# A change to a kernel

A Trainium2 kernel in raw Bass. Each change is traced through the code before it is run; then its result is given, and at the end why.

## The inputs

From the reference program:

~~~python
D_MODEL = 1024
BATCH = 1
SEQ = 512
DEPTH = 1
EPS = 1e-6
SGU_CHUNK = 128
SGU_GROUPS = 8
SGU_WIDTH = D_MODEL
SGU_GROUP_DIM = SGU_WIDTH // SGU_GROUPS
GLA_HEADS = 4
GLA_DK = D_MODEL // 2
GLA_DV = D_MODEL
GLA_HEAD_DK = GLA_DK // GLA_HEADS
GLA_HEAD_DV = GLA_DV // GLA_HEADS
GLA_LOWRANK = 16
GLA_GATE_NORMALIZER = 16.0
GLA_CHUNK = 64
D_FF = -(-(8 * D_MODEL) // (3 * 256)) * 256
IN_SIZES = (SGU_WIDTH, SGU_WIDTH, GLA_DK, GLA_DK, GLA_DV, GLA_DV, GLA_LOWRANK, D_MODEL, D_MODEL)
IN_COLS = 2 * SGU_WIDTH + 2 * GLA_DK + 2 * GLA_DV + GLA_LOWRANK + 2 * D_MODEL
kernel_name = "hybrid_gmlp_gla_gated_merge"
_drawn_inputs = setup_inputs
def setup_inputs(seed: int = 0) -> dict:
    key = jax.random.key(seed)
    ks = jax.random.split(key, 24)
    L = DEPTH
    nrm = jax.random.normal
    def dense(k, fan_in, fan_out):
        return nrm(k, (L, fan_in, fan_out), jnp.float32) * fan_in ** -0.5
    def gain(k, d):
        return 1.0 + 0.05 * nrm(k, (L, d), jnp.float32)
    return {
        "x": nrm(ks[0], (BATCH, SEQ, D_MODEL), jnp.float32),
        "norm1_w": gain(ks[1], D_MODEL),
        "w_in": dense(ks[2], D_MODEL, IN_COLS),
        "b_in": 0.02 * nrm(ks[3], (L, IN_COLS), jnp.float32),
        "sgu_ln_w": gain(ks[4], SGU_WIDTH),
        "sgu_ln_b": 0.02 * nrm(ks[5], (L, SGU_WIDTH), jnp.float32),
        "sgu_w": 0.5 * SGU_CHUNK ** -0.5 * nrm(ks[6], (L, SGU_GROUPS, SGU_CHUNK, SGU_CHUNK), jnp.float32),
        "sgu_b": 1.0 + 0.1 * nrm(ks[7], (L, SGU_GROUPS, SGU_CHUNK), jnp.float32),
        "w_gk2": dense(ks[8], GLA_LOWRANK, GLA_DK),
        "b_gk": 0.1 * nrm(ks[9], (L, GLA_DK), jnp.float32),
        "gla_norm_w": gain(ks[10], GLA_HEAD_DV),
        "w_branch_a": dense(ks[11], SGU_WIDTH, D_MODEL),
        "w_branch_b": dense(ks[12], GLA_DV, D_MODEL),
        "w_out": dense(ks[13], D_MODEL, D_MODEL),
        "norm2_w": gain(ks[14], D_MODEL),
        "w_ffn_gate": dense(ks[15], D_MODEL, D_FF),
        "w_ffn_up": dense(ks[16], D_MODEL, D_FF),
        "w_ffn_down": dense(ks[17], D_FF, D_MODEL),
        "final_norm_w": 1.0 + 0.05 * nrm(ks[18], (D_MODEL,), jnp.float32),
    }
def setup_inputs(seed=0):
    import zlib
    import numpy as np
    out = dict(_drawn_inputs(seed))
    spreads = {}
    factors = {'b_in': 3.514,
     'sgu_ln_w': 8.0,
     'sgu_ln_b': 38.011,
     'b_gk': 4.032,
     'gla_norm_w': 3.379,
     'sgu_b': 2.785,
     'norm2_w': 2.834}
    for name, (base, spread) in spreads.items():
        noise = np.random.default_rng([zlib.crc32(name.encode()), seed]).standard_normal(out[name].shape)
        drawn = base * np.exp(spread * noise) if base else spread * noise
        out[name] = __import__('jax').numpy.asarray(drawn.astype(out[name].dtype))
    for name, factor in factors.items():
        out[name] = (out[name] * factor).astype(out[name].dtype)
    return out
~~~

## The kernel

This version passes the check below. Parts that the changes do not touch are left out, as marked.

~~~python
from contextlib import ExitStack
import numpy as np
import concourse.bass as bass
from concourse import mybir
ALU = mybir.AluOpType
ACT = mybir.ActivationFunctionType
F32 = mybir.dt.float32
F32R = mybir.dt.float32r
BF16 = mybir.dt.bfloat16
U8 = mybir.dt.uint8
P = 128
SEQ = 512
D = 1024
TT = SEQ // P
KD = D // P
HEADS = 4
DK = 128
DV = 256
CHUNK = 64
NCH = SEQ // CHUNK
GROUPS = 8
LOWRANK = 16
DFF = 2816
KF = DFF // P
EPS = 1e-6
GATE_NORM = 16.0
KV_BANKS = (2, 3, 4, 5)
BLK = 2048
HALF = 512
C_U, C_V, C_Q, C_K, C_VG, C_R, C_LR, C_GA, C_GB = 0, 1024, 2048, 2560, 3072, 4096, 5120, 5136, 6160
B_VG = 0
B_QK = 8
B_RU = 12
B_MERGE = 20
B_OUT = 36
B_FFN = 40
FFN_IT = DFF // 256
B_DOWN = B_FFN + 2 * FFN_IT
DOWN_BLKS = KF // 2
N_BLKS = B_DOWN + DOWN_BLKS
K_QK, K_LR, K_R, K_U, K_GA, K_GB, K_BGK, K_GN, K_N1, K_N2, K_END = 0, 8, 9, 17, 25, 33, 41, 45, 47, 55, 63
WARM_UP = 17
KB = 1024
BASE = 16512
def build(nc, x, x_t, wstream, w_lr, cols, vbias, lnw, lnb, sgub, sgu_wt, w_gk2, ident_d, causal_d, finalw, out):
    with ExitStack() as ctx:
        def sb(name, kb, shape, dtype=F32):
            return nc.alloc_sbuf_tensor_at(name, shape, dtype, offset=BASE + int(kb * KB))
        def sem(name):
            return ctx.enter_context(nc.semaphore(name))
        raw = [sb(f"raw{s}", 8 * s, [P, BLK]) for s in range(2)]
        w_hi = [sb(f"w_hi{s}", 16 + 8 * s, [P, BLK], F32R) for s in range(2)]
        w_lo = [sb(f"w_lo{s}", 32 + 8 * s, [P, BLK], F32R) for s in range(2)]
        xt_hi = sb("xt_hi", 48, [P, KD, SEQ], F32R)
        xt_lo = sb("xt_lo", 64, [P, KD, SEQ], F32R)
# ... lines 56 to 62 left out
        ya_lo = sb("ya_lo", 96, [P, KD, SEQ], F32R)
        h = sb("h", 80, [P, TT, D])
        hn = sb("hn", 96, [P, 2, D])
        fw = sb("fw", 108, [P, D])
        xn_in = sb("xn_in", 112, [P, TT, D])
        vbias_bc = sb("vbias_bc", 128, [P, 2, D])
        lnw_bc = sb("lnw_bc", 136, [P, D])
        lnb_bc = sb("lnb_bc", 140, [P, D])
# ... lines 71 to 75 left out
        qk = sb("qk", 144, [P, 2 * HEADS, SEQ])
        yb_hi = sb("yb_hi", 144, [P, KD, SEQ], F32R)
        yb_lo = sb("yb_lo", 160, [P, KD, SEQ], F32R)
        htmp = [sb(f"htmp{s}", 144 + 4 * s, [P, 2, 4, P]) for s in range(2)]
        sq_junk0 = sb("sq_junk0", 190, [P, D])
        sq_junk = sb("sq_junk", 160, [P, D])
        sq_junk2 = sb("sq_junk2", 176, [P, D])
        g = sb("g", 160, [P, HEADS, SEQ])
        cum = sb("cum", 168, [P, NCH, CHUNK])
        rest = sb("rest", 170, [P, NCH, CHUNK])
        expb = sb("expb", 172, [P, NCH, CHUNK])
        ah = [sb(f"ah{s}", 160 + 4 * s, [P, 2, SEQ], F32R) for s in range(2)]
        al = [sb(f"al{s}", 168 + 4 * s, [P, 2, SEQ], F32R) for s in range(2)]
        ken = sb("ken", 176, [P, TT, P])
        osq = sb("osq", 176, [P, SEQ])
        sct = sb("sct", 178, [P, TT, P])
# ... lines 92 to 102 left out
        sg_b = sb("sg_b", 180, [P, 2, SEQ])
        prod_a = sb("prod_a", 184, [P, 2, SEQ])
        prod_b = sb("prod_b", 188, [P, 2, SEQ])
        sil = sb("sil", 176, [P, 2, SEQ])
        sgub_bc = sb("sgub_bc", 197, [P, GROUPS, P])
        swt = sb("swt", 201, [P, GROUPS, P])
        ident = sb("ident", 205, [P, P])
# ... lines 110 to 120 left out
        causal_f = sb("causal_f", 194.5, [P, P])
        bnst = sb("bnst", 194, [P, TT, 2, 6])
        bnag = sb("bnag", 194.25, [P, TT, 2])
        bank = [ctx.enter_context(nc.psum_tensor(f"bank{b}", [P, HALF], F32)) for b in range(8)]
        raw_landed = [sem(f"raw_landed{s}") for s in range(2)]
        first_half_low, second_half_low = sem("first_half_low"), sem("second_half_low")
        hi_ready, lo_ready, block_used = sem("hi_ready"), sem("lo_ready"), sem("block_used")
        x_landed = [sem(f"x_landed{t}") for t in range(TT)]
        xt_landed = [sem(f"xt_landed{q}") for q in range(4)]
# ... lines 130 to 132 left out
        h_landed, fw_landed, lr_landed = sem("h_landed"), sem("fw_landed"), sem("lr_landed")
# ... lines 134 to 140 left out
        turned, turned_w, xt_hi_ready, xt_ready = sem("turned"), sem("turned_w"), sem("xt_hi_ready"), sem("xt_ready")
# ... lines 142 to 160 left out
            sem("branch_done"), sem("branch_free"), sem("prod_ready"), sem("msum_ready"), sem("mg_hi_ready"))
        gate_done, up_done, sil_ready, act_ready = sem("gate_done"), sem("up_done"), sem("sil_ready"), sem("act_ready")
        ah_ready, al_ready = sem("ah_ready"), sem("al_ready")
        first_ms_ready = sem("first_ms_ready")
        h0_low = sem("h0_low")
        y_ready, y_stored = sem("y_ready"), sem("y_stored")
        block = ctx.enter_context(nc.Block())
        def wk(t, s):
            return t[s][:, :].rearrange("p (k n) -> p k n", k=KD)
# ... lines 170 to 172 left out
        def _(sp):
# ... lines 174 to 181 left out
            for t in range(2):
                sp.dma_start(xn_in[:, t, :], x[t * P:(t + 1) * P, :]).then_inc(x_landed[t], 16)
            sp.wait_ge(block0_low, 1)
            with sp.Fori(1, N_BLKS // 2) as i:
                for s in range(2):
                    sp.wait_ge(hi_ready, i * 2 + (s - 1))
                    sp.wait_ge(lo_ready, i * 2 + (s - 1))
                    sp.dma_start(raw[s][:, :], wstream[bass.ds(i * 2 + s, 1)].rearrange("a p n -> (a p) n")
                                 ).then_inc(raw_landed[s], 16)
            sp.wait_ge(hi_ready, N_BLKS - 2)
            sp.wait_ge(lo_ready, N_BLKS - 2)
            sp.dma_start(raw[0][:, :], wstream[N_BLKS - 1]).then_inc(raw_landed[0], 16)
            for t in range(TT - 1):
                sp.wait_ge(y_ready, 2 * t + 2)
                sp.dma_start(out[t * P:(t + 1) * P, :], h[:, t, :]).then_inc(y_stored, 16)
            for hf in range(2):
                sp.wait_ge(y_ready, 2 * TT - 1 + hf)
# ... lines 199 to 202 left out
        def _(pool):
            def low(b, s, landed):
                pool.wait_ge(raw_landed[s], landed)
                pool.wait_ge(hi_ready, b + 1)
                pool.tensor_tensor(w_lo[s][:, :], raw[s][:, :], w_hi[s][:, :], ALU.subtract).then_inc(lo_ready, 1)
            def low_shared(b, s, landed):
                pool.wait_ge(raw_landed[s], landed)
                pool.wait_ge(hi_ready, b + 1)
                pool.tensor_tensor(w_lo[s][:, 0:D], raw[s][:, 0:D], w_hi[s][:, 0:D], ALU.subtract
                                   ).then_inc(first_half_low, 1)
                pool.wait_ge(first_half_low, 1)
                pool.wait_ge(second_half_low, 1)
                pool.sem_inc(lo_ready, 1)
            pool.wait_ge(raw_landed[0], 16)
            pool.wait_ge(hi_ready, 1)
            pool.tensor_tensor(w_lo[0][:, D:BLK], raw[0][:, D:BLK], w_hi[0][:, D:BLK], ALU.subtract).then_inc(lo_ready, 1)
            low(1, 1, 16)
            pool.wait_ge(swt_landed, 16)
# ... lines 221 to 225 left out
            low(B_FFN, 0, 8 * B_FFN + 16)
            for hf in range(2):
                pool.wait_ge(xt_hi_ready, 4 + hf + 1)
                pool.tensor_tensor(xt_lo[:, 4 * hf:4 * hf + 4, 0:P], htmp[0][:, hf],
                                   xt_hi[:, 4 * hf:4 * hf + 4, 0:P], ALU.subtract).then_inc(h0_low, 1)
            low(B_FFN + 1, 1, 8 * B_FFN + 16)
            low_shared(B_FFN + 2, 0, 8 * (B_FFN + 4))
            low(B_FFN + 3, 1, 8 * (B_FFN + 4))
            with pool.Fori(B_FFN // 2 + 2, N_BLKS // 2) as i:
                for s in range(2):
                    low(i * 2 + s, s, i * 16 + 16)
            low(N_BLKS - 1, 0, 16 * (N_BLKS // 2 + 1))
        @block.scalar
        def _(a):
# ... lines 240 to 244 left out
            def high2(b, s, used, n):
                a.wait_ge(used, n)
                high(b, s, (b - s) * 8 + 16)
            def stats(src, t, junk, n0):
                a.activation(junk[:, :], src, ACT.Square, accum_out=ms[:, t:t + 1]).then_inc(sq_sum, 1)
                a.wait_ge(sq_sum, n0 + t + 1)
                a.activation(sd[:, t:t + 1], ms[:, t:t + 1], ACT.Sqrt, bias=eps, scale=1.0 / D).then_inc(sd_ready, 1)
            def split_turned(tmp, t):
                for hf in range(2):
                    a.wait_ge(turned_w, 2 * t + hf + 1)
                    a.activation(xt_hi[:, 4 * hf:4 * hf + 4, t * P:(t + 1) * P], tmp[:, hf], ACT.Copy
                                 ).then_inc(xt_hi_ready, 1)
            def x_high(q):
                a.wait_ge(weighed, 2 * q + 2)
                a.activation(xw_hi[:, 2 * q:2 * q + 2, :], xw[:, 2 * q:2 * q + 2, :], ACT.Copy).then_inc(xw_hi_ready, 1)
            x_high(0)
            a.wait_ge(first_half_landed, 16)
# ... lines 262 to 372 left out
                                 ).then_inc(mg_hi_ready, 1)
            a.wait_ge(branch_done, 2 * KD)
            a.dma_start(h[:, :, :], x.rearrange("(t p) n -> p t n", p=P)).then_inc(h_landed, 16)
            a.dma_start(fw[:, :], finalw.partition_broadcast(P)).then_inc(fw_landed, 16)
            for j in range(3):
                high2(B_OUT + 2 + j, j % 2, block_used, 6 + j + 1)
            a.activation(warm[0], eps, ACT.Sqrt)
            def stats_h(t):
                a.wait_ge(acc_free, 24 + 2 * t + 2)
                stats(h[:, t, :], t, sq_junk, TT)
            def normalise_h(t):
                a.wait_ge(rstd_ready, TT + t + 1)
                if t >= 2:
                    a.wait_ge(turned, 2 * (t - 1))
                a.activation(hn[:, t % 2, :], h[:, t, :], ACT.Identity, scale=rstd[:, t:t + 1]).then_inc(norm_ready, 1)
            stats_h(0)
            normalise_h(0)
            stats_h(1)
            normalise_h(1)
            split_turned(htmp[0], 0)
            split_turned(htmp[1], 1)
            high2(B_FFN + 1, 1, acc_done, 24)
            stats_h(2)
            normalise_h(2)
            stats_h(3)
            normalise_h(3)
            split_turned(htmp[0], 2)
            split_turned(htmp[1], 3)
            def gates(i, first=False):
                for t in range(2):
                    a.wait_ge(gate_done, i * 2 + (t + 1))
                    if not first:
                        a.wait_ge(act_ready, i * 2 + (t - 1))
                    a.activation(sil[:, t, :], bank[t][:, :], ACT.Silu).then_inc(sil_ready, 1)
                high2(i * 2 + (B_FFN + 2), 0, gate_done, i * 2 + 2)
                high2(i * 2 + (B_FFN + 3), 1, up_done, i * 2 + 2)
            def act_high(m, s):
                a.activation(ah[s][:, :, :], act[:, bass.ds(m * 2, 2), :], ACT.Copy).then_inc(ah_ready, 1)
            gates(0, True)
            a.wait_ge(act_ready, 2)
            act_high(0, 0)
            with a.Fori(1, FFN_IT) as i:
                gates(i)
            act_high(1, 1)
            high2(B_DOWN + 2, 0, block_used, 9 + 1)
            a.wait_ge(act_ready, KF)
            act_high(2, 0)
            with a.Fori(0, 4) as i:
                for s in range(2):
# ... lines 422 to 437 left out
        def _(v):
# ... lines 439 to 441 left out
            v.wait_ge(keep_set, 1)
            v.memset(keep[:, :].rearrange("p (c t) -> p c t", t=CHUNK)[:, :, 0:1], 0.0).then_inc(keep_set, 1)
            v.wait_ge(par_landed, 16)
            def weigh_turned(tmp, t):
                for hf in range(2):
                    n = 2 * t + hf
                    v.wait_ge(turned, n + 1)
                    if t == 2:
                        v.wait_ge(h0_low, hf + 1)
                    elif t == 3:
                        v.wait_ge(xt_ready, 4 + hf + 1)
                    w = par[:, K_N2 + 4 * hf:K_N2 + 4 * hf + 4].unsqueeze(2).broadcast_to([P, 4, P])
                    v.tensor_tensor(tmp[:, hf], bank[2 * t + hf][:, :].rearrange("p (k t) -> p k t", k=4), w, ALU.mult
                                    ).then_inc(turned_w, 1)
            def low_turned(tmp, t):
                for hf in range(2):
                    v.wait_ge(xt_hi_ready, 4 + 2 * t + hf + 1)
                    v.tensor_tensor(xt_lo[:, 4 * hf:4 * hf + 4, t * P:(t + 1) * P], tmp[:, hf],
                                    xt_hi[:, 4 * hf:4 * hf + 4, t * P:(t + 1) * P], ALU.subtract).then_inc(xt_ready, 1)
            def low_second_half(b, s, landed):
                v.wait_ge(raw_landed[s], landed)
                v.wait_ge(hi_ready, b + 1)
                v.tensor_tensor(w_lo[s][:, D:BLK], raw[s][:, D:BLK], w_hi[s][:, D:BLK], ALU.subtract
                                ).then_inc(second_half_low, 1)
            for q in range(4):
                v.wait_ge(xt_landed[q], 16)
                for k in (2 * q, 2 * q + 1):
# ... lines 469 to 625 left out
            def residual(t, n0):
                for hf in range(2):
                    v.wait_ge(acc_done, n0 + 2 * t + hf + 1)
                    hs = h[:, t, hf * HALF:(hf + 1) * HALF]
                    v.tensor_tensor(hs, bank[2 * t + hf][:, :], hs, ALU.add).then_inc(acc_free, 1)
            v.wait_ge(h_landed, 16)
            def rstd_h(t):
                v.wait_ge(sd_ready, TT + t + 1)
                v.reciprocal(rstd[:, t:t + 1], sd[:, t:t + 1]).then_inc(rstd_ready, 1)
            residual(0, 16)
            rstd_h(0)
            residual(1, 16)
            rstd_h(1)
            weigh_turned(htmp[0], 0)
            residual(2, 16)
            weigh_turned(htmp[1], 1)
            low_turned(htmp[1], 1)
            rstd_h(2)
            residual(3, 16)
            rstd_h(3)
            weigh_turned(htmp[0], 2)
            low_turned(htmp[0], 2)
            weigh_turned(htmp[1], 3)
            low_turned(htmp[1], 3)
            def gated(i):
                for t in range(2):
                    v.wait_ge(sil_ready, i * 2 + (t + 1))
                    v.wait_ge(up_done, i * 2 + (t + 1))
                    v.tensor_tensor(act[:, bass.ds(i * 2 + t, 1), :], bank[2 + t][:, :].unsqueeze(1),
                                    sil[:, t:t + 1, :], ALU.mult).then_inc(act_ready, 1)
            def act_low(m, s):
                v.wait_ge(ah_ready, m + 1)
                v.tensor_tensor(al[s][:, :, :], act[:, bass.ds(m * 2, 2), :], ah[s][:, :, :], ALU.subtract
                                ).then_inc(al_ready, 1)
            low_second_half(B_FFN + 2, 0, 8 * (B_FFN + 4))
            gated(0)
            act_low(0, 0)
            with v.Fori(1, FFN_IT) as i:
                gated(i)
            act_low(1, 1)
            act_low(2, 0)
            with v.Fori(0, 4) as i:
                for s in range(2):
                    act_low(i * 2 + (3 + s), 1 - s)
# ... lines 670 to 687 left out
        def _(pe):
# ... lines 689 to 695 left out
            def arrived(b):
                pe.wait_ge(hi_ready, b + 1)
                pe.wait_ge(lo_ready, b + 1)
            def tile_T(dst, wh, wl, t, rh, rl, ts=slice(0, SEQ)):
                cs = slice(t * P, (t + 1) * P)
                for k in range(KD):
                    pe.matmul(dst, wh[:, k, cs], rh[:, k, ts], start=(k == 0), stop=False)
                    pe.matmul(dst, wh[:, k, cs], rl[:, k, ts], start=False, stop=False)
                    last = pe.matmul(dst, wl[:, k, cs], rh[:, k, ts], start=False, stop=(k == KD - 1))
                return last
            def block_N(s, lh, ll, first, last, before=None, between=None, order=range(TT)):
                wh, wl = wn(w_hi, s), wn(w_lo, s)
                for t in order:
                    if before is not None:
                        before(t)
                    for hf in range(2):
                        cs = slice(hf * HALF, (hf + 1) * HALF)
                        for k in range(2):
                            ts = slice(t * P, (t + 1) * P)
                            dst = bank[2 * t + hf][:, :]
                            pe.matmul(dst, lh[:, k, ts], wh[:, k, cs], start=(first and k == 0), stop=False)
                            pe.matmul(dst, lh[:, k, ts], wl[:, k, cs], start=False, stop=False)
                            mm = pe.matmul(dst, ll[:, k, ts], wh[:, k, cs], start=False, stop=(last and k == 1))
                        if last:
                            mm.then_inc(acc_done, 1)
                        if between is not None and hf == 0:
                            between(t)
                if not last:
                    mm.then_inc(block_used, 1)
# ... lines 725 to 755 left out
                def free(t):
                    if b == 4:
                        pe.wait_ge(acc_free, 8 + 2 * t + 2)
                        if t == 0:
                            pe.wait_ge(row_ready, 1)
# ... lines 761 to 886 left out
                tile_T(bank[t][:, s1], wk(w_hi, 0), wk(w_lo, 0), t, xt_hi, xt_lo, s1).then_inc(gate_done, 1)
            for t in range(2):
                tile_T(bank[2 + t][:, s1], wk(w_hi, 1), wk(w_lo, 1), t, xt_hi, xt_lo, s1).then_inc(up_done, 1)
            with pe.Fori(1, FFN_IT) as i:
                arrived(i * 2 + B_FFN)
                for t in range(2):
                    pe.wait_ge(sil_ready, i * 2 + (t - 1))
                    tile_T(bank[t][:, :], wk(w_hi, 0), wk(w_lo, 0), t, xt_hi, xt_lo).then_inc(gate_done, 1)
                arrived(i * 2 + (B_FFN + 1))
                for t in range(2):
                    pe.wait_ge(act_ready, i * 2 + (t - 1))
                    tile_T(bank[2 + t][:, :], wk(w_hi, 1), wk(w_lo, 1), t, xt_hi, xt_lo).then_inc(up_done, 1)
            def down(m, s, first=False, last=False):
                arrived(m + B_DOWN)
                pe.wait_ge(al_ready, m + 1)
                def free(t):
                    if first and t == 0:
                        pe.wait_ge(sil_ready, KF)
                    if first and t == 1:
                        pe.wait_ge(act_ready, KF)
                block_N(s, ah[s], al[s], first, last, free)
            down(0, 0, first=True)
            with pe.Fori(0, 4) as i:
# ... lines 910 to 913 left out
def _t_block(w, c0):
    return w[:, c0:c0 + 256].reshape(KD, P, 256).transpose(1, 0, 2).reshape(P, BLK)
# ... lines 916 to 928 left out
def kernel(x, norm1_w, w_in, b_in, sgu_ln_w, sgu_ln_b, sgu_w, sgu_b, w_gk2, b_gk, gla_norm_w,
# ... lines 930 to 970 left out
    aps = {k: nc.dram_tensor(k, a.shape, mybir.dt.from_np(a.dtype), kind="ExternalInput").ap() for k, a in arrays.items()}
    aps["out"] = nc.dram_tensor("out", (SEQ, D), F32, kind="ExternalOutput").ap()
# ... lines 973 to 976 left out
~~~

## The check

Each version is built for the chip and then run in the instruction-level simulator with its race detector on. The run must end, and the outputs must be finite and agree with the reference within bounds. A version can fail by a data race, a semaphore race, a deadlock, NaN or inf, wrong values, a read of memory that it has not written, or a refusal by the build. The simulator fills memory that was never written with NaN and refuses most reads of bytes that still belong to an earlier tile.

## Change 1, to the kernel above

~~~diff
--- before.py
+++ after.py
@@ -35,9 +35,12 @@
 B_OUT = 36
 B_FFN = 40
 FFN_IT = DFF // 256
-B_DOWN = B_FFN + 2 * FFN_IT
+PAIRS = FFN_IT - 1
+HT = SEQ // 2
 DOWN_BLKS = KF // 2
+B_DOWN = B_FFN + 2
 N_BLKS = B_DOWN + DOWN_BLKS
+SKIPPED = 2 * PAIRS
 K_QK, K_LR, K_R, K_U, K_GA, K_GB, K_BGK, K_GN, K_N1, K_N2, K_END = 0, 8, 9, 17, 25, 33, 41, 45, 47, 55, 63
 WARM_UP = 17
 KB = 1024
@@ -63,7 +66,12 @@
         ya_lo = sb("ya_lo", 96, [P, KD, SEQ], F32R)
         h = sb("h", 80, [P, TT, D])
         hn = sb("hn", 96, [P, 2, D])
+        cq = sb("cq", 96, [P, 4, 2, HT])
+        silp = sb("silp", 104, [P, 4, HT])
         fw = sb("fw", 108, [P, D])
+        p1 = sb("p1", 108, [P, 2 * HT])
+        u2 = sb("u2", 110, [P, 2 * HT])
+        u3 = sb("u3", 205, [P, 2 * HT])
         xn_in = sb("xn_in", 112, [P, TT, D])
         vbias_bc = sb("vbias_bc", 128, [P, 2, D])
         lnw_bc = sb("lnw_bc", 136, [P, D])
@@ -76,7 +84,14 @@
         qk = sb("qk", 144, [P, 2 * HEADS, SEQ])
         yb_hi = sb("yb_hi", 144, [P, KD, SEQ], F32R)
         yb_lo = sb("yb_lo", 160, [P, KD, SEQ], F32R)
-        htmp = [sb(f"htmp{s}", 144 + 4 * s, [P, 2, 4, P]) for s in range(2)]
+        hx = sb("hx", 140, [P, KD, SEQ])
+        tf = [sb(f"tf{n}", 124 + 4 * n, [P, 4, HT]) for n in range(4)]
+        tb_hi = [sb(f"tb_hi{n}", 156 + 8 * n, [P, 4, HT], F32R) for n in range(3)]
+        tb_lo = [sb(f"tb_lo{n}", 160 + 8 * n, [P, 4, HT], F32R) for n in range(3)]
+        wp = sb("wp", 0, [P, 2, KD, 2 * P])
+        SLOT = {"A11": 181, "S1": 189, "S2": 197, "S3": 16, "A12": 32, "A22": 24, "S4": 40}
+        op_hi = {n: sb(f"{n}_hi", kb, [P, 2, 4, P], F32R) for n, kb in SLOT.items()}
+        op_lo = {n: sb(f"{n}_lo", kb + 4, [P, 2, 4, P], F32R) for n, kb in SLOT.items()}
         sq_junk0 = sb("sq_junk0", 190, [P, D])
         sq_junk = sb("sq_junk", 160, [P, D])
         sq_junk2 = sb("sq_junk2", 176, [P, D])
@@ -84,8 +99,8 @@
         cum = sb("cum", 168, [P, NCH, CHUNK])
         rest = sb("rest", 170, [P, NCH, CHUNK])
         expb = sb("expb", 172, [P, NCH, CHUNK])
-        ah = [sb(f"ah{s}", 160 + 4 * s, [P, 2, SEQ], F32R) for s in range(2)]
-        al = [sb(f"al{s}", 168 + 4 * s, [P, 2, SEQ], F32R) for s in range(2)]
+        ah = [sb(f"ah{s}", 181 + 4 * s, [P, 2, SEQ], F32R) for s in range(2)]
+        al = [sb(f"al{s}", 189 + 4 * s, [P, 2, SEQ], F32R) for s in range(2)]
         ken = sb("ken", 176, [P, TT, P])
         osq = sb("osq", 176, [P, SEQ])
         sct = sb("sct", 178, [P, TT, P])
@@ -103,7 +118,7 @@
         sg_b = sb("sg_b", 180, [P, 2, SEQ])
         prod_a = sb("prod_a", 184, [P, 2, SEQ])
         prod_b = sb("prod_b", 188, [P, 2, SEQ])
-        sil = sb("sil", 176, [P, 2, SEQ])
+        sil = sb("sil", 104, [P, 2, SEQ])
         sgub_bc = sb("sgub_bc", 197, [P, GROUPS, P])
         swt = sb("swt", 201, [P, GROUPS, P])
         ident = sb("ident", 205, [P, P])
@@ -121,9 +136,11 @@
         causal_f = sb("causal_f", 194.5, [P, P])
         bnst = sb("bnst", 194, [P, TT, 2, 6])
         bnag = sb("bnag", 194.25, [P, TT, 2])
-        bank = [ctx.enter_context(nc.psum_tensor(f"bank{b}", [P, HALF], F32)) for b in range(8)]
+        acc = ctx.enter_context(nc.psum_tensor("acc", [P, 8, HALF], F32))
+        bank = [acc[:, b, :] for b in range(8)]
+        chain = acc[:, 4:6, :].rearrange("p a (k n) -> p a k n", k=4)
+        diff = acc[:, 6:8, :].rearrange("p a (k n) -> p a k n", k=4)
         raw_landed = [sem(f"raw_landed{s}") for s in range(2)]
-        first_half_low, second_half_low = sem("first_half_low"), sem("second_half_low")
         hi_ready, lo_ready, block_used = sem("hi_ready"), sem("lo_ready"), sem("block_used")
         x_landed = [sem(f"x_landed{t}") for t in range(TT)]
         xt_landed = [sem(f"xt_landed{q}") for q in range(4)]
@@ -161,6 +178,11 @@
             sem("branch_done"), sem("branch_free"), sem("prod_ready"), sem("msum_ready"), sem("mg_hi_ready"))
         gate_done, up_done, sil_ready, act_ready = sem("gate_done"), sem("up_done"), sem("sil_ready"), sem("act_ready")
         ah_ready, al_ready = sem("ah_ready"), sem("al_ready")
+        k1_landed, k2_landed, a21_copied = sem("k1_landed"), sem("k2_landed"), sem("a21_copied")
+        s_formed, op_high, s_low, plain_low = sem("s_formed"), sem("op_high"), sem("s_low"), sem("plain_low")
+        t_formed, t_high, t_low = sem("t_formed"), sem("t_high"), sem("t_low")
+        product_done, taken, joined = sem("product_done"), sem("taken"), sem("joined")
+        silp_ready, pair_ready = sem("silp_ready"), sem("pair_ready")
         first_ms_ready = sem("first_ms_ready")
         h0_low = sem("h0_low")
         y_ready, y_stored = sem("y_ready"), sem("y_stored")
@@ -182,15 +204,43 @@
             for t in range(2):
                 sp.dma_start(xn_in[:, t, :], x[t * P:(t + 1) * P, :]).then_inc(x_landed[t], 16)
             sp.wait_ge(block0_low, 1)
-            with sp.Fori(1, N_BLKS // 2) as i:
+            with sp.Fori(1, B_DOWN // 2) as i:
                 for s in range(2):
                     sp.wait_ge(hi_ready, i * 2 + (s - 1))
                     sp.wait_ge(lo_ready, i * 2 + (s - 1))
                     sp.dma_start(raw[s][:, :], wstream[bass.ds(i * 2 + s, 1)].rearrange("a p n -> (a p) n")
                                  ).then_inc(raw_landed[s], 16)
+            def pair_half(src, hf, landed):
+                ks = slice(4 * hf, 4 * hf + 4)
+                sp.dma_start(wp[:, :, ks, :], src.rearrange("a p (k n) -> p a k n", k=KD)[:, :, ks, :]
+                             ).then_inc(landed, 16)
+            sp.wait_ge(hi_ready, B_DOWN)
+            sp.wait_ge(lo_ready, B_DOWN)
+            pair_half(wstream[B_DOWN:B_DOWN + 2], 0, k1_landed)
+            pair_half(wstream[B_DOWN:B_DOWN + 2], 1, k2_landed)
+            with sp.Fori(1, PAIRS) as i:
+                sp.wait_ge(op_high, i * 7 + (1 - 7))
+                sp.wait_ge(plain_low, i * 3 + (1 - 3))
+                sp.wait_ge(s_formed, i * 4 + (3 - 4))
+                pair_half(wstream[bass.ds(i * 2 + B_DOWN, 2)], 0, k1_landed)
+                sp.wait_ge(op_high, i * 7 + (6 - 7))
+                sp.wait_ge(plain_low, i * 3)
+                sp.wait_ge(s_formed, i * 4)
+                pair_half(wstream[bass.ds(i * 2 + B_DOWN, 2)], 1, k2_landed)
+            sp.wait_ge(op_high, PAIRS * 7 - 1)
+            sp.wait_ge(plain_low, PAIRS * 3)
+            sp.wait_ge(s_formed, PAIRS * 4)
+            for s in range(2):
+                sp.dma_start(raw[s][:, :], wstream[B_DOWN + SKIPPED + s]).then_inc(raw_landed[s], 16)
+            with sp.Fori(B_DOWN // 2 + 1, N_BLKS // 2) as i:
+                for s in range(2):
+                    sp.wait_ge(hi_ready, i * 2 + (s - 1))
+                    sp.wait_ge(lo_ready, i * 2 + (s - 1))
+                    sp.dma_start(raw[s][:, :], wstream[bass.ds(i * 2 + (SKIPPED + s), 1)].rearrange("a p n -> (a p) n")
+                                 ).then_inc(raw_landed[s], 16)
             sp.wait_ge(hi_ready, N_BLKS - 2)
             sp.wait_ge(lo_ready, N_BLKS - 2)
-            sp.dma_start(raw[0][:, :], wstream[N_BLKS - 1]).then_inc(raw_landed[0], 16)
+            sp.dma_start(raw[0][:, :], wstream[N_BLKS + SKIPPED - 1]).then_inc(raw_landed[0], 16)
             for t in range(TT - 1):
                 sp.wait_ge(y_ready, 2 * t + 2)
                 sp.dma_start(out[t * P:(t + 1) * P, :], h[:, t, :]).then_inc(y_stored, 16)
@@ -205,14 +255,6 @@
                 pool.wait_ge(raw_landed[s], landed)
                 pool.wait_ge(hi_ready, b + 1)
                 pool.tensor_tensor(w_lo[s][:, :], raw[s][:, :], w_hi[s][:, :], ALU.subtract).then_inc(lo_ready, 1)
-            def low_shared(b, s, landed):
-                pool.wait_ge(raw_landed[s], landed)
-                pool.wait_ge(hi_ready, b + 1)
-                pool.tensor_tensor(w_lo[s][:, 0:D], raw[s][:, 0:D], w_hi[s][:, 0:D], ALU.subtract
-                                   ).then_inc(first_half_low, 1)
-                pool.wait_ge(first_half_low, 1)
-                pool.wait_ge(second_half_low, 1)
-                pool.sem_inc(lo_ready, 1)
             pool.wait_ge(raw_landed[0], 16)
             pool.wait_ge(hi_ready, 1)
             pool.tensor_tensor(w_lo[0][:, D:BLK], raw[0][:, D:BLK], w_hi[0][:, D:BLK], ALU.subtract).then_inc(lo_ready, 1)
@@ -226,12 +268,37 @@
             low(B_FFN, 0, 8 * B_FFN + 16)
             for hf in range(2):
                 pool.wait_ge(xt_hi_ready, 4 + hf + 1)
-                pool.tensor_tensor(xt_lo[:, 4 * hf:4 * hf + 4, 0:P], htmp[0][:, hf],
+                pool.tensor_tensor(xt_lo[:, 4 * hf:4 * hf + 4, 0:P], hx[:, 4 * hf:4 * hf + 4, 0:P],
                                    xt_hi[:, 4 * hf:4 * hf + 4, 0:P], ALU.subtract).then_inc(h0_low, 1)
             low(B_FFN + 1, 1, 8 * B_FFN + 16)
-            low_shared(B_FFN + 2, 0, 8 * (B_FFN + 4))
-            low(B_FFN + 3, 1, 8 * (B_FFN + 4))
-            with pool.Fori(B_FFN // 2 + 2, N_BLKS // 2) as i:
+            def plain(name, ks, cs, high):
+                pool.wait_ge(op_high, high)
+                pool.tensor_tensor(op_lo[name][:, :, :, :], wp[:, :, ks, cs], op_hi[name][:, :, :, :], ALU.subtract
+                                   ).then_inc(plain_low, 1)
+            def a11_low(high):
+                plain("A11", slice(0, 4), slice(0, P), high)
+            def a12_a22_low(high12, high22):
+                plain("A12", slice(4, 8), slice(0, P), high12)
+                plain("A22", slice(4, 8), slice(P, 2 * P), high22)
+            def gated_pair(p, n):
+                pool.wait_ge(silp_ready, n)
+                pool.tensor_tensor(act[:, bass.ds(p * 2, 2), :].rearrange("p a (h t) -> p (a h) t", h=2),
+                                   silp[:, :, :], cq[:, :, 1, :], ALU.mult).then_inc(pair_ready, 1)
+            a11_low(1)
+            a12_a22_low(5, 6)
+            a11_low(7 + 1)
+            a12_a22_low(7 + 5, 7 + 6)
+            with pool.Fori(2, PAIRS) as p:
+                gated_pair(p - 1, p - 1)
+                a11_low(p * 7 + 1)
+                a12_a22_low(p * 7 + 5, p * 7 + 6)
+            gated_pair(PAIRS - 1, PAIRS - 1)
+            pool.wait_ge(product_done, 7 * PAIRS - 2)
+            low(B_DOWN, 0, 8 * B_DOWN + 16)
+            gated_pair(PAIRS, PAIRS)
+            pool.wait_ge(product_done, 7 * PAIRS)
+            low(B_DOWN + 1, 1, 8 * B_DOWN + 16)
+            with pool.Fori(B_DOWN // 2 + 1, N_BLKS // 2) as i:
                 for s in range(2):
                     low(i * 2 + s, s, i * 16 + 16)
             low(N_BLKS - 1, 0, 16 * (N_BLKS // 2 + 1))
@@ -249,11 +316,11 @@
                 a.activation(junk[:, :], src, ACT.Square, accum_out=ms[:, t:t + 1]).then_inc(sq_sum, 1)
                 a.wait_ge(sq_sum, n0 + t + 1)
                 a.activation(sd[:, t:t + 1], ms[:, t:t + 1], ACT.Sqrt, bias=eps, scale=1.0 / D).then_inc(sd_ready, 1)
-            def split_turned(tmp, t):
+            def split_turned(t):
                 for hf in range(2):
                     a.wait_ge(turned_w, 2 * t + hf + 1)
-                    a.activation(xt_hi[:, 4 * hf:4 * hf + 4, t * P:(t + 1) * P], tmp[:, hf], ACT.Copy
-                                 ).then_inc(xt_hi_ready, 1)
+                    ks, ts = slice(4 * hf, 4 * hf + 4), slice(t * P, (t + 1) * P)
+                    a.activation(xt_hi[:, ks, ts], hx[:, ks, ts], ACT.Copy).then_inc(xt_hi_ready, 1)
             def x_high(q):
                 a.wait_ge(weighed, 2 * q + 2)
                 a.activation(xw_hi[:, 2 * q:2 * q + 2, :], xw[:, 2 * q:2 * q + 2, :], ACT.Copy).then_inc(xw_hi_ready, 1)
@@ -373,7 +440,6 @@
                                  ).then_inc(mg_hi_ready, 1)
             a.wait_ge(branch_done, 2 * KD)
             a.dma_start(h[:, :, :], x.rearrange("(t p) n -> p t n", p=P)).then_inc(h_landed, 16)
-            a.dma_start(fw[:, :], finalw.partition_broadcast(P)).then_inc(fw_landed, 16)
             for j in range(3):
                 high2(B_OUT + 2 + j, j % 2, block_used, 6 + j + 1)
             a.activation(warm[0], eps, ACT.Sqrt)
@@ -389,33 +455,99 @@
             normalise_h(0)
             stats_h(1)
             normalise_h(1)
-            split_turned(htmp[0], 0)
-            split_turned(htmp[1], 1)
+            split_turned(0)
+            split_turned(1)
             high2(B_FFN + 1, 1, acc_done, 24)
             stats_h(2)
             normalise_h(2)
             stats_h(3)
             normalise_h(3)
-            split_turned(htmp[0], 2)
-            split_turned(htmp[1], 3)
-            def gates(i, first=False):
-                for t in range(2):
-                    a.wait_ge(gate_done, i * 2 + (t + 1))
-                    if not first:
-                        a.wait_ge(act_ready, i * 2 + (t - 1))
-                    a.activation(sil[:, t, :], bank[t][:, :], ACT.Silu).then_inc(sil_ready, 1)
-                high2(i * 2 + (B_FFN + 2), 0, gate_done, i * 2 + 2)
-                high2(i * 2 + (B_FFN + 3), 1, up_done, i * 2 + 2)
+            split_turned(2)
+            split_turned(3)
+            def t_split(n, dst):
+                a.wait_ge(t_formed, n + 1)
+                a.activation(dst, tf[n][:, :, :], ACT.Copy).then_inc(t_high, 1)
+            def a21_copy(landed):
+                a.wait_ge(k1_landed, landed)
+                a.activation(diff, wp[:, :, 0:4, P:2 * P], ACT.Copy).then_inc(a21_copied, 1)
+            def plain_high(name, ks, cs, landed, n):
+                a.wait_ge(landed, n)
+                a.activation(op_hi[name][:, :, :, :], wp[:, :, ks, cs], ACT.Copy).then_inc(op_high, 1)
+            def s_high(name, src, formed):
+                a.wait_ge(s_formed, formed)
+                a.activation(op_hi[name][:, :, :, :], src, ACT.Copy).then_inc(op_high, 1)
+            def gate(t):
+                a.wait_ge(gate_done, t + 1)
+                a.activation(sil[:, t, :], bank[t][:, :], ACT.Silu).then_inc(sil_ready, 1)
+            a21_copy(16)
+            t_split(0, tb_hi[0][:, :, :])
+            plain_high("A11", slice(0, 4), slice(0, P), k1_landed, 16)
+            s_high("S1", chain, 1)
+            t_split(1, tb_hi[1][:, :, :])
+            t_split(2, tb_hi[2][:, :, :])
+            gate(0)
+            gate(1)
+            s_high("S2", chain, 2)
+            a.wait_ge(up_done, 2)
+            s_high("S3", diff, 3)
+            plain_high("A12", slice(4, 8), slice(0, P), k2_landed, 16)
+            t_split(3, xt_hi[:, 0:4, HT:SEQ])
+            plain_high("A22", slice(4, 8), slice(P, 2 * P), k2_landed, 16)
+            s_high("S4", chain, 4)
+            def pair_silu(n):
+                a.wait_ge(joined, n * 5)
+                a.wait_ge(taken, n * 2)
+                a.activation(silp[:, :, :], cq[:, :, 0, :], ACT.Silu).then_inc(silp_ready, 1)
+            def take_p1(p, first=False):
+                a.wait_ge(product_done, p * 7 + (1 - 7))
+                if not first:
+                    a.wait_ge(joined, p * 5 + (1 - 10))
+                a.activation(p1[:, :], bank[0][:, :], ACT.Copy).then_inc(taken, 1)
+            def take_c11(p, first=False):
+                a.wait_ge(product_done, p * 7 + (5 - 7))
+                if not first:
+                    a.wait_ge(pair_ready, p - 1)
+                a.activation(cq[:, 0, :, :], bank[0][:, :].rearrange("p (g t) -> p g t", g=2), ACT.Copy).then_inc(taken, 1)
+            def pair(p, first=False):
+                if not first:
+                    a.wait_ge(product_done, p * 7 - 7)
+                    s_high("S4", chain, p * 4)
+                a.wait_ge(s_low, p * 4 - 1)
+                a21_copy(p * 16 + 16)
+                if not first:
+                    pair_silu(p - 1)
+                take_p1(p, first)
+                plain_high("A11", slice(0, 4), slice(0, P), k1_landed, p * 16 + 16)
+                a.wait_ge(product_done, p * 7 + (2 - 7))
+                s_high("S1", chain, p * 4 + 1)
+                a.wait_ge(product_done, p * 7 + (3 - 7))
+                s_high("S2", chain, p * 4 + 2)
+                a.wait_ge(product_done, p * 7 + (4 - 7))
+                s_high("S3", diff, p * 4 + 3)
+                take_c11(p, first)
+                plain_high("A12", slice(4, 8), slice(0, P), k2_landed, p * 16 + 16)
+                a.wait_ge(product_done, p * 7 + (6 - 7))
+                plain_high("A22", slice(4, 8), slice(P, 2 * P), k2_landed, p * 16 + 16)
             def act_high(m, s):
                 a.activation(ah[s][:, :, :], act[:, bass.ds(m * 2, 2), :], ACT.Copy).then_inc(ah_ready, 1)
-            gates(0, True)
+            pair(1, True)
+            with a.Fori(2, PAIRS) as p:
+                pair(p)
+            a.wait_ge(product_done, PAIRS * 7 - 7)
+            s_high("S4", chain, PAIRS * 4)
+            pair_silu(PAIRS - 1)
+            take_p1(PAIRS)
             a.wait_ge(act_ready, 2)
             act_high(0, 0)
-            with a.Fori(1, FFN_IT) as i:
-                gates(i)
+            a.wait_ge(pair_ready, 1)
             act_high(1, 1)
+            high2(B_DOWN, 0, product_done, PAIRS * 7 - 3)
+            take_c11(PAIRS)
+            high2(B_DOWN + 1, 1, product_done, PAIRS * 7 - 1)
+            pair_silu(PAIRS)
+            a.wait_ge(pair_ready, PAIRS)
+            a.dma_start(fw[:, :], finalw.partition_broadcast(P)).then_inc(fw_landed, 16)
             high2(B_DOWN + 2, 0, block_used, 9 + 1)
-            a.wait_ge(act_ready, KF)
             act_high(2, 0)
             with a.Fori(0, 4) as i:
                 for s in range(2):
@@ -442,27 +574,19 @@
             v.wait_ge(keep_set, 1)
             v.memset(keep[:, :].rearrange("p (c t) -> p c t", t=CHUNK)[:, :, 0:1], 0.0).then_inc(keep_set, 1)
             v.wait_ge(par_landed, 16)
-            def weigh_turned(tmp, t):
+            def weigh_turned(t):
                 for hf in range(2):
                     n = 2 * t + hf
                     v.wait_ge(turned, n + 1)
-                    if t == 2:
-                        v.wait_ge(h0_low, hf + 1)
-                    elif t == 3:
-                        v.wait_ge(xt_ready, 4 + hf + 1)
+                    ks = slice(4 * hf, 4 * hf + 4)
                     w = par[:, K_N2 + 4 * hf:K_N2 + 4 * hf + 4].unsqueeze(2).broadcast_to([P, 4, P])
-                    v.tensor_tensor(tmp[:, hf], bank[2 * t + hf][:, :].rearrange("p (k t) -> p k t", k=4), w, ALU.mult
+                    v.tensor_tensor(hx[:, ks, t * P:(t + 1) * P], bank[2 * t + hf][:, :].rearrange("p (k t) -> p k t", k=4), w, ALU.mult
                                     ).then_inc(turned_w, 1)
-            def low_turned(tmp, t):
+            def low_turned(t):
                 for hf in range(2):
                     v.wait_ge(xt_hi_ready, 4 + 2 * t + hf + 1)
-                    v.tensor_tensor(xt_lo[:, 4 * hf:4 * hf + 4, t * P:(t + 1) * P], tmp[:, hf],
-                                    xt_hi[:, 4 * hf:4 * hf + 4, t * P:(t + 1) * P], ALU.subtract).then_inc(xt_ready, 1)
-            def low_second_half(b, s, landed):
-                v.wait_ge(raw_landed[s], landed)
-                v.wait_ge(hi_ready, b + 1)
-                v.tensor_tensor(w_lo[s][:, D:BLK], raw[s][:, D:BLK], w_hi[s][:, D:BLK], ALU.subtract
-                                ).then_inc(second_half_low, 1)
+                    ks, ts = slice(4 * hf, 4 * hf + 4), slice(t * P, (t + 1) * P)
+                    v.tensor_tensor(xt_lo[:, ks, ts], hx[:, ks, ts], xt_hi[:, ks, ts], ALU.subtract).then_inc(xt_ready, 1)
             for q in range(4):
                 v.wait_ge(xt_landed[q], 16)
                 for k in (2 * q, 2 * q + 1):
@@ -636,33 +760,119 @@
             rstd_h(0)
             residual(1, 16)
             rstd_h(1)
-            weigh_turned(htmp[0], 0)
+            weigh_turned(0)
             residual(2, 16)
-            weigh_turned(htmp[1], 1)
-            low_turned(htmp[1], 1)
+            weigh_turned(1)
+            low_turned(1)
             rstd_h(2)
             residual(3, 16)
             rstd_h(3)
-            weigh_turned(htmp[0], 2)
-            low_turned(htmp[0], 2)
-            weigh_turned(htmp[1], 3)
-            low_turned(htmp[1], 3)
-            def gated(i):
-                for t in range(2):
-                    v.wait_ge(sil_ready, i * 2 + (t + 1))
-                    v.wait_ge(up_done, i * 2 + (t + 1))
-                    v.tensor_tensor(act[:, bass.ds(i * 2 + t, 1), :], bank[2 + t][:, :].unsqueeze(1),
-                                    sil[:, t:t + 1, :], ALU.mult).then_inc(act_ready, 1)
+            weigh_turned(2)
+            low_turned(2)
+            weigh_turned(3)
+            low_turned(3)
+            b11, b12 = hx[:, 0:4, 0:HT], hx[:, 0:4, HT:SEQ]
+            b21, b22 = hx[:, 4:8, 0:HT], hx[:, 4:8, HT:SEQ]
+            def t_low_of(n, dst, high):
+                v.wait_ge(t_high, n + 1)
+                v.tensor_tensor(dst, tf[n][:, :, :], high, ALU.subtract).then_inc(t_low, 1)
+            a11, a12 = wp[:, :, 0:4, 0:P], wp[:, :, 4:8, 0:P]
+            a22 = wp[:, :, 4:8, P:2 * P]
+            def form_s1(landed, copied):
+                v.wait_ge(a21_copied, copied)
+                v.wait_ge(k2_landed, landed)
+                v.tensor_tensor(chain, diff, a22, ALU.add).then_inc(s_formed, 1)
+            def form_s2():
+                v.tensor_tensor(chain, chain, a11, ALU.subtract).then_inc(s_formed, 1)
+            def form_s3():
+                v.tensor_tensor(diff, a11, diff, ALU.subtract).then_inc(s_formed, 1)
+            def form_s4():
+                v.tensor_tensor(chain, a12, chain, ALU.subtract).then_inc(s_formed, 1)
+            def s_low_of(name, src, high):
+                v.wait_ge(op_high, high)
+                v.tensor_tensor(op_lo[name][:, :, :, :], src, op_hi[name][:, :, :, :], ALU.subtract).then_inc(s_low, 1)
+            v.wait_ge(turned_w, 2 * TT)
+            v.tensor_tensor(tf[0][:, :, :], b12, b11, ALU.subtract).then_inc(t_formed, 1)
+            form_s1(16, 1)
+            v.wait_ge(t_formed, 1)
+            v.tensor_tensor(tf[1][:, :, :], b22, tf[0][:, :, :], ALU.subtract).then_inc(t_formed, 1)
+            v.tensor_tensor(tf[2][:, :, :], b22, b12, ALU.subtract).then_inc(t_formed, 1)
+            t_low_of(0, tb_lo[0][:, :, :], tb_hi[0][:, :, :])
+            s_low_of("S1", chain, 2)
+            v.wait_ge(s_low, 1)
+            form_s2()
+            v.wait_ge(t_formed, 2)
+            v.tensor_tensor(tf[3][:, :, :], b21, tf[1][:, :, :], ALU.subtract).then_inc(t_formed, 1)
+            t_low_of(1, tb_lo[1][:, :, :], tb_hi[1][:, :, :])
+            t_low_of(2, tb_lo[2][:, :, :], tb_hi[2][:, :, :])
+            form_s3()
+            for t in range(2):
+                v.wait_ge(sil_ready, t + 1)
+                v.wait_ge(up_done, t + 1)
+                v.tensor_tensor(act[:, t, :], bank[2 + t][:, :], sil[:, t, :], ALU.mult).then_inc(act_ready, 1)
+            s_low_of("S2", chain, 3)
+            s_low_of("S3", diff, 4)
+            v.wait_ge(s_low, 2)
+            form_s4()
+            t_low_of(3, xt_lo[:, 0:4, HT:SEQ], xt_hi[:, 0:4, HT:SEQ])
+            s_low_of("S4", chain, 7)
+            def join_u2(p):
+                v.wait_ge(product_done, p * 7 + (3 - 7))
+                v.wait_ge(taken, p * 2 - 1)
+                v.tensor_tensor(u2[:, :], bank[1][:, :], p1[:, :], ALU.add).then_inc(joined, 1)
+            def join_u3(p):
+                v.wait_ge(product_done, p * 7 + (4 - 7))
+                v.wait_ge(joined, p * 5 + (1 - 5))
+                v.tensor_tensor(u3[:, :], bank[3][:, :], u2[:, :], ALU.add).then_inc(joined, 1)
+            def quarter(n, b, u):
+                return v.tensor_tensor(cq[:, n, :, :], bank[b][:, :].rearrange("p (g t) -> p g t", g=2),
+                                       u[:, :].rearrange("p (g t) -> p g t", g=2), ALU.add)
+            def join_c22(p, first=False):
+                if not first:
+                    v.wait_ge(pair_ready, p - 1)
+                v.wait_ge(joined, p * 5 + (2 - 5))
+                quarter(3, 2, u3).then_inc(joined, 1)
+            def join_c21(p):
+                v.wait_ge(product_done, p * 7 + (6 - 7))
+                quarter(2, 3, u2).then_inc(joined, 1)
+            def join_c12(p):
+                v.wait_ge(product_done, p * 7)
+                quarter(1, 2, u2).then_inc(joined, 1)
+            def pair(p, first=False):
+                if not first:
+                    join_c12(p - 1)
+                    s_low_of("S4", chain, p * 7)
+                v.wait_ge(s_low, p * 4)
+                form_s1(p * 16 + 16, p + 1)
+                s_low_of("S1", chain, p * 7 + 2)
+                v.wait_ge(s_low, p * 4 + 1)
+                form_s2()
+                form_s3()
+                join_u2(p)
+                s_low_of("S2", chain, p * 7 + 3)
+                join_u3(p)
+                join_c22(p, first)
+                s_low_of("S3", diff, p * 7 + 4)
+                v.wait_ge(s_low, p * 4 + 2)
+                form_s4()
+                join_c21(p)
             def act_low(m, s):
                 v.wait_ge(ah_ready, m + 1)
                 v.tensor_tensor(al[s][:, :, :], act[:, bass.ds(m * 2, 2), :], ah[s][:, :, :], ALU.subtract
                                 ).then_inc(al_ready, 1)
-            low_second_half(B_FFN + 2, 0, 8 * (B_FFN + 4))
-            gated(0)
+            pair(1, True)
+            with v.Fori(2, PAIRS) as p:
+                pair(p)
+            join_c12(PAIRS - 1)
+            s_low_of("S4", chain, PAIRS * 7)
+            v.wait_ge(product_done, PAIRS * 7 - 5)
             act_low(0, 0)
-            with v.Fori(1, FFN_IT) as i:
-                gated(i)
+            join_u2(PAIRS)
+            join_u3(PAIRS)
+            join_c22(PAIRS)
             act_low(1, 1)
+            join_c21(PAIRS)
+            join_c12(PAIRS)
             act_low(2, 0)
             with v.Fori(0, 4) as i:
                 for s in range(2):
@@ -887,23 +1097,69 @@
                 tile_T(bank[t][:, s1], wk(w_hi, 0), wk(w_lo, 0), t, xt_hi, xt_lo, s1).then_inc(gate_done, 1)
             for t in range(2):
                 tile_T(bank[2 + t][:, s1], wk(w_hi, 1), wk(w_lo, 1), t, xt_hi, xt_lo, s1).then_inc(up_done, 1)
-            with pe.Fori(1, FFN_IT) as i:
-                arrived(i * 2 + B_FFN)
-                for t in range(2):
-                    pe.wait_ge(sil_ready, i * 2 + (t - 1))
-                    tile_T(bank[t][:, :], wk(w_hi, 0), wk(w_lo, 0), t, xt_hi, xt_lo).then_inc(gate_done, 1)
-                arrived(i * 2 + (B_FFN + 1))
-                for t in range(2):
-                    pe.wait_ge(act_ready, i * 2 + (t - 1))
-                    tile_T(bank[2 + t][:, :], wk(w_hi, 1), wk(w_lo, 1), t, xt_hi, xt_lo).then_inc(up_done, 1)
+            x11 = (xt_hi[:, 0:4, 0:HT], xt_lo[:, 0:4, 0:HT])
+            x21 = (xt_hi[:, 4:8, 0:HT], xt_lo[:, 4:8, 0:HT])
+            x22 = (xt_hi[:, 4:8, HT:SEQ], xt_lo[:, 4:8, HT:SEQ])
+            t1, t2, t3 = ((tb_hi[n], tb_lo[n]) for n in range(3))
+            t4 = (xt_hi[:, 0:4, HT:SEQ], xt_lo[:, 0:4, HT:SEQ])
+            def product(name, x, b, start):
+                wh, wl = op_hi[name], op_lo[name]
+                for g in range(2):
+                    dst = bank[b][:, g * HT:(g + 1) * HT]
+                    for k in range(4):
+                        pe.matmul(dst, wh[:, g, k, :], x[0][:, k, :], start=(start and g == 0 and k == 0), stop=False,
+                                  skip_group_check=True)
+                        pe.matmul(dst, wh[:, g, k, :], x[1][:, k, :], start=False, stop=False, skip_group_check=True)
+                        mm = pe.matmul(dst, wl[:, g, k, :], x[0][:, k, :], start=False, stop=(k == 3),
+                                       skip_group_check=True)
+                mm.then_inc(product_done, 1)
+            def pair(p, first=False):
+                pe.wait_ge(op_high, p * 7 + (1 - 7))
+                pe.wait_ge(plain_low, p * 3 + (1 - 3))
+                if first:
+                    pe.wait_ge(sil_ready, 1)
+                else:
+                    pe.wait_ge(taken, p * 2 - 2)
+                product("A11", x11, 0, True)
+                pe.wait_ge(s_low, p * 4 + (1 - 4))
+                if first:
+                    pe.wait_ge(t_low, 1)
+                    pe.wait_ge(act_ready, 1)
+                else:
+                    pe.wait_ge(joined, p * 5 - 5)
+                product("S1", t1, 2, True)
+                pe.wait_ge(s_low, p * 4 + (2 - 4))
+                if first:
+                    pe.wait_ge(t_low, 2)
+                    pe.wait_ge(sil_ready, 2)
+                product("S2", t2, 1, True)
+                pe.wait_ge(s_low, p * 4 + (3 - 4))
+                if first:
+                    pe.wait_ge(t_low, 3)
+                    pe.wait_ge(act_ready, 2)
+                product("S3", t3, 3, True)
+                pe.wait_ge(plain_low, p * 3 - 1)
+                pe.wait_ge(taken, p * 2 - 1)
+                product("A12", x21, 0, False)
+                pe.wait_ge(plain_low, p * 3)
+                pe.wait_ge(joined, p * 5 + (2 - 5))
+                if first:
+                    pe.wait_ge(t_low, 4)
+                product("A22", t4, 3, False)
+                pe.wait_ge(s_low, p * 4)
+                pe.wait_ge(joined, p * 5 + (3 - 5))
+                product("S4", x22, 2, False)
+            pair(1, True)
+            with pe.Fori(2, PAIRS + 1) as p:
+                pair(p)
             def down(m, s, first=False, last=False):
                 arrived(m + B_DOWN)
                 pe.wait_ge(al_ready, m + 1)
                 def free(t):
                     if first and t == 0:
-                        pe.wait_ge(sil_ready, KF)
+                        pe.wait_ge(taken, 2 * PAIRS)
                     if first and t == 1:
-                        pe.wait_ge(act_ready, KF)
+                        pe.wait_ge(joined, 5 * PAIRS)
                 block_N(s, ah[s], al[s], first, last, free)
             down(0, 0, first=True)
             with pe.Fori(0, 4) as i:
~~~

### Trace

1. Hunks in order.
   - Constants: PAIRS=10, HT=256, B_DOWN=42, N_BLKS=53, SKIPPED=20.
   - SBUF: cq, silp, p1, u2, u3, hx, tf, tb, wp and seven op slots are new; ah, al and sil move.
   - PSUM: one `acc` tensor; `chain` is banks 4-5, `diff` banks 6-7.
   - New semaphores.
   - sp loads weight pairs into wp (0-16 KB); pool makes plain lows and gated pairs.
   - a makes highs, takes and Silu, and issues the fw load later; v forms S and T and joins; pe runs seven products per pair; the `down` waits change.

2. Algebra. T1=b12-b11, T2=b22-T1, T3=b22-b12, T4=b21-T2. S1=A21+A22, S2=S1-A11, S3=A11-A21, S4=A12-S2.
   - Bank 0 holds A11·b11 and then adds A12·b21, giving C11. u2 is A11·b11 + S2·T2.
   - C22 is u2 + bank 3 + bank 2. C21 is bank 3 after A22·T4, plus u2. C12 is bank 2 after S4·b22, plus u2.
   - These are the correct Winograd sums. cq order 0..3 = C11, C12, C21, C22 matches `"p a (h t) -> p (a h) t"`, and g=0 is gate, g=1 is up. Set p-1 fills act rows 2p and 2p+1.

3. Has_written bits. `start=(start and g == 0 and k == 0)` clears the bank once, so the other half finds clear bits and overwrites. The PSUM page of the Trainium skill states both facts. `A12` into bank 0, `A22` into 3 and `S4` into 2 use start False over set bits and so add. Nothing else clears those banks in between.

4. Stream indices. The first sp loop loads blocks 2..41. Pairs i=0..9 read 42..61. raw gets 62 and 63, the loop i=22..25 reads 64..71, and the last is 72. raw_landed[0] had 21 loads, or 336; the next makes 352 = 8*42+16, which is what `low(B_DOWN...)` and `high2(B_DOWN...)` ask.

5. Can wp be overwritten too soon? Highs per set run A11,S1,S2,S3,A12,A22,S4. For i=1 the first half waits op_high 1, plain_low 1, s_formed 3. The A21 copy precedes the A11 high on a, and S2 and S3 are the last readers of a11. The second half waits 6, 3, 4, covering A22 high, both plain lows and S4. At i=9 they are 57, 25, 35 and 62, 27, 36. raw waits 69, 30, 40. All readers are covered.

6. Do op slots get rewritten under pe? In a's `pair(p)`, A11 follows take_p1 (product_done 7p-6), S1 waits 7p-5, S2 7p-4, S3 7p-3, A12 follows take_c11 (7p-2), A22 7p-1, and S4 7(p+1)-7. Each names the previous product from that slot. The low halves wait for the matching op_high: at p=1, S1 9, S2 10, S3 11, S4 14. These agree with seven highs per set.

7. First use of old weight slots. S3 lies on w_hi0, A22 on w_hi1, A12 on w_lo0, S4 on w_lo1. On a, `a.wait_ge(up_done, 2)` precedes all four highs, and the lows follow the highs. t_split(3) over xt_hi columns 256-511 comes after the same wait. xt_lo follows t_high 4, and pe takes `t_low, 4`.

8. chain and diff. form_s1 writes banks 4-5 after turned_w 8; a21_copy follows split_turned(3), so bank 6-7 reads are over.
   - S1 high waits s_formed; S1 low waits that high; form_s2 waits s_low. form_s3 touches diff while a reads chain, which are different banks.
   - form_s4 waits s_low 4p+2, after a's S2 read. The next a21_copy waits s_low 4p-1, the old S3 low: 3 at p=1, 35 at p=9.
   - Same-engine read-after-write, which the VectorE page warns is not safe by queue order alone, is closed in each case through op_high, `joined`, `t_formed` or s_low.

9. Operand rules. Every v op has one PSUM input at most; pool touches only SBUF; PSUM writes are 4-byte. Patterns have at most three free dimensions. The advanced page allows a read over several banks.

10. Banks 0-3. For set p-1: A11 waits taken 2p-2; S1 waits joined 5p-5, which also covers old reads of banks 1 and 3; A12 waits taken 2p-1; A22 joined 5p-3 (u3 made); S4 joined 5p-2 (c22 made). For p=1, sil_ready and act_ready guard the old reads. u3 waits u2 through joined 5p-4, and c22 waits u3 through 5p-3.

11. cq, silp, p1. take_c11 and join_c22 wait pair_ready p-1, which follows the Silu through silp_ready. silp is rewritten after the earlier take_c11 saw pair_ready p-2. p1 waits joined 5p-9, the prior u2.

12. Deadlock? First phase: sp needs hi and lo 42, both made beforehand. v forms S1, then T2 and T3; a splits them and reaches gate; v does S2, T4 and S3, then waits sil; nothing circles.
   - Pair 2: v join_c12(1) waits product 7, whose inputs date from set 0 and joined 3. a makes S4 (14), copies A21, does Silu(1), takes p1. Pool gated_pair(1) then releases take_c11(2).
   - Pair 9 has the same shape. Tail: a takes p1(10), makes ah 0 and 1, then block 42 high. v's act_low(0,0) needs ah_ready 1, then joins 46..48; pe's A22 and S4 follow; joined 50 lets Silu(10) run, then pair_ready 10. block_used 10 needs only down(0). It terminates.

13. Handover to down. ah/al sit on A11 and S1 slots: a has seen product 64, v waits 65. w_hi0 waits 67, w_hi1 69, w_lo0 68, w_lo1 70, matching S3, A22, A12, S4. down t=0 waits only `taken, 2 * PAIRS`; is bank 1 still read by join_u2(10)? pe's earlier wait for joined 47 in pair 10 closes it. Banks 4-7 are covered by s_low 40. The fw DMA over p1/u2 follows pair_ready 10.

14. Space. hx 140-156, tb 156-180, slots 181-205 and u3 205-207 KB do not meet. u3 covers ident, whose last transposes fed turned_w 8. The placement of mg, act, par and the small statistics lies in omitted lines. hx now starts at 140 instead of 144 KB; whether anything live sits there, or between 205.5 and 207, cannot be read.

15. Weighing: no printed line yields a fault. The riskiest new access is down's start on bank 1 against join_u2(10), closed by `pe.wait_ge(joined, p * 5 + (2 - 5))`. The remaining doubt is overlap with unseen allocations. The forecast is a pass.

Verdict before the run: it passes the check (chance of passing: 82 in 100).

### Result

The version passed the check. It also gave the right result on a Trainium2 chip.

## Why change 1 passed

A near version failed with a data race:

~~~text
RaceCondition: Single-core race (core 0)
READ(cq_67) without proper synchronization with prior op WRITE(cq_67) which is Activation instruction #216, but this READ is only synchronized with Activation instructions through #215.
Prior Instruction I-868 : ACT Activation wait:S[product_done]>=5 out=[dt.float32@cq_67_set:[[2048, 128], [1, 512]]] in=[dt.float32@acc_set:[[4096, 128], [1, 512]], 0, 1, 0] func=ActivationFunctionType.Copy  update:S[taken]++1
[cut]
~~~

From that version to this one:

~~~diff
--- before.py
+++ after.py
@@ -497,4 +497,5 @@
             def pair_silu(n):
                 a.wait_ge(joined, n * 5)
+                a.wait_ge(taken, n * 2)
                 a.activation(silp[:, :, :], cq[:, :, 0, :], ACT.Silu).then_inc(silp_ready, 1)
             def take_p1(p, first=False):
~~~

The tightest new place is `pair_silu`, where Activation reads `cq[:, :, 0, :]`, a quarter of which Activation itself wrote in `take_c11`. For n=1, `a.wait_ge(joined, n * 5)` proves v's five joins. It does not prove the C11 copy: v does not wait on that copy before its fifth join, and pe's `S4` product waits only `joined` and `s_low`. In that pair pe's last demand on `taken` is `p * 2 - 1`, which is the p1 copy; the C11 copy is increment `2p`.

`a.wait_ge(taken, n * 2)` supplies the missing order. The near version lacks only that line. Its message names the write as Activation I-868, with `wait:S[product_done]>=5`, output `cq_67` and update `taken`: `take_c11(1)`. The reader is likely the Silu of `pair_silu(1)`, since the message does not print it. "only synchronized with Activation instructions through #215" means that the earlier waits stop one instruction short of #216.

The deciding rule comes from the message: a read needs a wait or an explicit drain covering the earlier write, even on one engine. The VectorE page of the Trainium skill agrees that a same-engine read-after-write is not made safe by queue order, and gives a ScalarE case of a stale accumulator output. The version shown also ran right on the chip; the near version on the chip is not run.

The trace in hindsight. The forecast was right, but no step named the line that mattered. Step 11 treated `cq`, yet only its overwrite after `pair_ready`; the Silu's read of Activation's own copy was not traced. Step 8 is false in "closed in each case through op_high, joined, t_formed or s_low": the `cq` case is closed by `taken`, at 2n. The other counts recompute correctly, including 57, 25, 35 in step 5, 352 in step 4 and 64 to 70 in step 13. Step 14 left overlaps with omitted allocations open; the pass settles them for the checker, and the chip result fits.

To carry over. When an engine's read of a buffer gathers parts written by several engines, check a wait for each writer, the reading engine included; a count raised by the other engines need not imply its own earlier write has completed.
